# Two-layer modulated transformer with Winograd FFN, Fourier, neighbourhood and latent attention

A Trainium2 kernel in Tile, and a series of changes to it. Each change is traced through the code, then its result is given.

In ffn's products and in down, each matmul operand is split into a rounded F32R part and a remainder, and mm3 sums three products of the parts in PSUM. In ffn, each Mat forms a block of gate (g) or up (u) outputs from seven Winograd products: raw weights come by DMA through the ring `w32p`, whose `w32` tag has six slots, and are split into `whi` and `wlo` tiles of `wp`, eight slots per tag. ScalarE and VectorE combine the products into acts, held in four `ah` and four `al` slots of ap, and down multiplies acts by ffn_d weights and adds the gated result into xk. Between products, tick advances a generator, pump, that computes further modulation vectors one weight block at a time. The framework generates the semaphores from the reads and writes of each tile in code order, and a slot passes to the next tile of its tag once all accesses of the earlier tile are done.

## The inputs

The reference program's inputs, by name, type and shape:

~~~text
x: float32 [1, 512, 1024]
c: float32 [1, 1024]
ctx: float32 [1, 256, 1024]
c_ctx: float32 [1024]
ada_w: float32 [2, 1024, 9216]
ada_b: float32 [2, 9216]
norm_g: float32 [2, 3, 1024]
ffn_w_gate: float32 [2, 2, 1024, 2816]
ffn_w_up: float32 [2, 2, 1024, 2816]
ffn_w_down: float32 [2, 2, 2816, 1024]
ab_w_in: float32 [1, 1024, 2048]
ab_rpb: float32 [1, 8, 15, 31]
ab_w_out: float32 [1, 1024, 1024]
mla_w_in: float32 [1, 1024, 576]
mla_g_q: float32 [1, 384]
mla_g_kv: float32 [1, 128]
mla_w_uq: float32 [1, 384, 1536]
mla_w_uk: float32 [1, 128, 1024]
mla_w_uv: float32 [1, 128, 1024]
mla_w_o: float32 [1, 1024, 1024]
final_g: float32 [1024]
~~~

## The kernel

This version passes the check below. Parts that the changes do not touch are left out, as marked.

~~~python
from contextlib import ExitStack, contextmanager
import numpy as np
import concourse.bass as bass
import concourse.tile as tile
from concourse import mybir
from concourse.masks import make_identity
F32 = mybir.dt.float32
F32R = mybir.dt.float32r
AF = mybir.ActivationFunctionType
ALU = mybir.AluOpType
AX = mybir.AxisListType
P = 128
D = 1024
KD = D // P
SEQ = 512
CTX = 256
T = SEQ + CTX
FF = 2816
NF = FF // P
EPS = 1e-6
NEG = -1e30
LAT = (0, SEQ, 0)
CTXG = (SEQ, CTX, 1)
BOTH = (LAT, CTXG)
HALVES = ((0, 256, 0), (256, 256, 0))
NH = 260
NC = 130
def _program(tc, A, stages=None):
    nc = tc.nc
    es = ExitStack()
    PS = bass.MemoryType.PSUM
    def pool(name, bufs, stack=es, **kw):
        return stack.enter_context(tc.tile_pool(name=name, bufs=bufs, **kw))
# ... lines 34 to 40 left out
    def psum_scope(**tags):
        with ExitStack() as st:
            old = dict(psum)
            for tag, bufs in tags.items():
                psum[tag] = pool("ps_" + tag, bufs, st, space=PS)
            yield
            psum.clear()
            psum.update(old)
    def bgt():
        return psum["bg"].tile([P, 1024], F32, name="bg")
    def smt(tag="sm"):
        return psum[tag].tile([P, 512], F32, name=tag)
    ident = const.tile([P, P], F32, name="ident")
    make_identity(nc, ident)
    ones = const.tile([P, P], F32, name="ones")
    nc.vector.memset(ones, 1.0)
    eps = const.tile([P, 1], F32, name="eps")
    nc.vector.memset(eps, EPS)
    def cload(name, shape):
        t = const.tile(shape, F32, name="c_" + name)
        nc.scalar.dma_start(t, A[name])
        return t
# ... lines 63 to 68 left out
    sc = const.tile([P, KD, 2], F32, name="sc")
    nc.scalar.activation(sc, cond, AF.Silu)
    def make_sel(p):
        sel = p.tile([P, KD, 4, 32], F32R, name="sel")
        nc.vector.memset(sel.bitcast(F32), 0.0)
        for q in range(4):
            nc.scalar.copy(sel[:, :, q, 0:2], sc)
            nc.vector.tensor_tensor(sel[:, :, q, 2:4], sc, sel[:, :, q, 0:2].bitcast(F32), op=ALU.subtract)
        return sel
    onesel = const.tile([P, 2, 4, 32], F32R, name="onesel")
# ... lines 79 to 82 left out
    for k in range(KD):
        xk.append(const.tile([P, T], F32, name=f"x{k}"))
    def xload(k, g):
        sl = slice(g[0], g[0] + g[1])
        nc.sync.dma_start(xk[k][:, sl], A["xT"][k][:, sl])
    mod = [[const.tile([P, KD, 2], F32, name=f"mod{l}_{m}") for m in range(9)] for l in range(2)]
    amul = [[const.tile([P, KD, 2], F32, name=f"am{l}_{j}") for j in range(3)] for l in range(2)]
    def split(hi, lo, src, eng=None):
        nc.scalar.copy(hi, src)
        (eng or nc.vector).tensor_tensor(lo, src, hi.bitcast(F32), op=ALU.subtract)
    def wsplit(src, cols=512):
        hi = wp.tile([P, 512], F32R, name="whi")
        lo = wp.tile([P, 512], F32R, name="wlo")
        split(hi[:, :cols], lo[:, :cols], src)
        return hi, lo
    def wraw(src, ring=None):
        w = (ring or w32p).tile([P, 512], F32, name="w32")
        w = w[:, :src.shape[-1]]
        nc.sync.dma_start(w, src)
        return w
    def wload(src, ring=None):
        cols = src.shape[-1]
        out = []
        for c in range(0, cols, 512):
            n = min(512, cols - c)
            out.append(wsplit(wraw(src[:, c:c + n], ring), n))
        return out
    def wcols(w, c0, n=P):
        t, o = divmod(c0, 512)
        return [z[:, o:o + n] for z in w[t]]
    def mod_done(l, m):
        j, kind = divmod(m, 3)
        if kind == 1:
            nc.vector.scalar_tensor_tensor(amul[l][j], mod[l][m], 1.0, ng[:, 3 * l + j],
                                           op0=ALU.add, op1=ALU.mult)
        if kind == 2 and j != 1:
            nc.vector.tensor_scalar(mod[l][m], mod[l][m], 0.5, None, op0=ALU.mult)
    def mod_spread(l, m, ps, ncol, tpool, half=None):
        cols = 1024 if half is None else 512
        k0 = 4 * (half or 0)
        ks = slice(k0, k0 + cols // P)
        t = tpool.tile([P, cols], F32, name="gt", bufs=1)
        nc.vector.transpose(t, ps)
        tv = t.rearrange("p (n q j) -> p n q j", q=4, j=32)
        for q in range(4):
            r = slice(32 * q, 32 * q + 32)
            o = mod[l][m][r, ks]
            nc.vector.tensor_tensor(o, tv[r, :, q, 0:2], adab[r, l, m * KD + ks.start:m * KD + ks.stop, :],
                                    op=ALU.add)
            if ncol == 4:
                nc.vector.tensor_tensor(o, o, tv[r, :, q, 2:4], op=ALU.add)
        if half != 0:
            mod_done(l, m)
    def gemv_first(sel, tpool, ring):
        for m in (1, 0):
            ps = bgt()
            for k in range(KD):
                w = wload(A["ada_w"][0, k * P:(k + 1) * P, m * D:(m + 1) * D], ring=ring)
                xload(k, LAT if m == 1 else CTXG)
                st_ = sel[:, k].rearrange("p a b -> p (a b)")
                for half in range(2):
                    c = slice(half * 512, (half + 1) * 512)
                    nc.tensor.matmul(ps[:, c], st_, w[half][0], start=(k == 0), stop=False)
                    nc.tensor.matmul(ps[:, c], st_, w[half][1], start=False, stop=(k == KD - 1))
            mod_spread(0, m, ps, 4, tpool)
    def graw(src, p):
        w = p.tile([P, 512], F32, name="gw", bufs=2)
        nc.sync.dma_start(w, src)
        return w
    def gemv(l, m, acc_pool):
        for half in range(2):
            cols = slice(m * D + half * 512, m * D + (half + 1) * 512)
            acc = [acc_pool.tile([P, 512], F32, name=f"gacc{v}", bufs=1) for v in range(2)]
            for k in range(KD):
                w = graw(A["ada_w"][l, k * P:(k + 1) * P, cols], acc_pool)
                for v in range(2):
                    if k == 0:
                        nc.vector.tensor_scalar(acc[v], w, sc[:, k, v:v + 1], None, op0=ALU.mult)
                    else:
                        nc.vector.scalar_tensor_tensor(acc[v], w, sc[:, k, v:v + 1], acc[v],
                                                       op0=ALU.mult, op1=ALU.add)
                if k < KD - 1:
                    yield
            ps = smt("nr")
            for v in range(2):
                hi, lo = wsplit(acc[v])
                st_ = onesel[:, v].rearrange("p a b -> p (a b)")
                nc.tensor.matmul(ps, st_, hi, start=(v == 0), stop=False)
                nc.tensor.matmul(ps, st_, lo, start=False, stop=(v == 1))
            mod_spread(l, m, ps, 2, acc_pool, half)
            yield
    def gemv_pe(l, m, acc_pool, sel):
        for half in range(2):
            cols = slice(m * D + half * 512, m * D + (half + 1) * 512)
            ps = smt("nr")
            for k in range(KD):
                hi, lo = wsplit(graw(A["ada_w"][l, k * P:(k + 1) * P, cols], acc_pool))
                st_ = sel[:, k].rearrange("p a b -> p (a b)")
                nc.tensor.matmul(ps, st_, hi, start=(k == 0), stop=False)
                nc.tensor.matmul(ps, st_, lo, start=False, stop=(k == KD - 1))
                if k < KD - 1:
                    yield
            mod_spread(l, m, ps, 4, acc_pool, half)
            yield
    def rms_rows(srcs, n, dim, np_, adder=None, tag="sm"):
        adder = adder or nc.vector
        acc = np_.tile([P, 512], F32, name="acc", bufs=2)
        for i, s in enumerate(srcs):
            if i == 0:
                nc.scalar.activation(acc[:, :n], s, AF.Square)
            else:
                sq = np_.tile([P, 512], F32, name="sq", bufs=2)
# ... lines 195 to 200 left out
        st = tiny.tile([P, 12], F32, name="st")
# ... lines 202 to 209 left out
        dg = np_.tile([P, 512], F32, name="dg", bufs=1)
# ... lines 211 to 215 left out
    def norm(l, j, groups, hh, hl, np_):
        a = amul[l][j]
        sh = mod[l][3 * j]
        def one(t0, n, v, tag):
            with tc.high_priority(offset=400):
                pb = rms_rows([xk[k][:, t0:t0 + n] for k in range(KD)], n, D, np_, nc.gpsimd, tag)
            for k in range(KD):
                s = slice(t0, t0 + n)
                tmp = np_.tile([P, 512], F32, name="tmp", bufs=2)
                nc.vector.scalar_tensor_tensor(tmp[:, :n], xk[k][:, s], a[:, k, v:v + 1], pb[:, :n],
                                               op0=ALU.mult, op1=ALU.mult)
                hi, lo = hx(hh, k, t0, n), hx(hl, k, t0, n)
                nc.scalar.activation(hi, tmp[:, :n], AF.Identity, bias=sh[:, k, v:v + 1])
                nc.vector.scalar_tensor_tensor(lo, tmp[:, :n], sh[:, k, v:v + 1], hi.bitcast(F32),
                                               op0=ALU.add, op1=ALU.subtract)
        for i, (t0, n, v) in enumerate(groups):
            one(t0, n, v, "sm" if i else "nr")
    def mm3(out, whi, wlo, xhi, xlo, first=True, last=True, more=False):
        nc.tensor.matmul(out, whi, xhi, start=first, stop=False, skip_group_check=more)
        nc.tensor.matmul(out, whi, xlo, start=False, stop=False, skip_group_check=more)
        nc.tensor.matmul(out, wlo, xhi, start=False, stop=last, skip_group_check=more)
    def proj(outs, wts, hh, hl, groups, group_major=False):
        both = list(zip(outs, wts))
        if group_major:
            order = [(k, groups[0], b) for k in range(KD) for b in both]
            order += [(k, g, b) for g in groups[1:] for b in both for k in range(KD)]
        else:
            order = [(k, g, b) for k in range(KD) for g in groups for b in both]
        for k, (t0, n, v), (ps, w) in order:
            mm3(ps[:, t0:t0 + n], *wcols(w, k * P), hx(hh, k, t0, n), hx(hl, k, t0, n),
                k == 0, k == KD - 1)
    def down(acts, wts, gate, groups, ds=range(KD)):
        na = len(acts)
        for d in ds:
            pd = [smt() for _ in groups]
            for p, (t0, n, v) in zip(pd, groups):
                s = slice(t0, t0 + n)
                for i in range(na):
                    mm3(p[:, :n], *wcols(wts[i], d * P), acts[i][0][:, s], acts[i][1][:, s],
                        i == 0, i == na - 1)
                nc.vector.scalar_tensor_tensor(xk[d][:, s], p[:, :n], gate[:, d, v:v + 1], xk[d][:, s],
                                               op0=ALU.mult, op1=ALU.add)
    def hpool(stack):
        hp = [pool(f"hp{g}", 1, stack) for g in range(2)]
        out = []
        for z in "hl":
            out.append([[hp[g].tile([P, n], F32R, name=f"h{z}{g}{k}") for k in range(KD)]
                        for g, n in enumerate((SEQ, CTX))])
        return out
    def hx(h, k, t0, n):
        return h[0][k][:, t0:t0 + n] if t0 < SEQ else h[1][k][:, t0 - SEQ:t0 - SEQ + n]
    def wnorm(l, j, groups, nh, hp, cp, np_):
        a = amul[l][j]
        sh = mod[l][3 * j]
        B = {nm: ([hp.tile([P, nh], F32R, name=f"{nm}h{k}") for k in range(4)], [None] * 4)
             for nm in ("B11", "B21", "B22", "T1", "T2", "T3", "T4")}
        raw = {}
        def stage(name, k, kk, c0, c1, t0, v, pb, o=0):
            if (name, k) not in raw:
                raw[name, k] = (cp.tile([P, nh], F32, name="c") if name == "B21" else
                                hp.tile([P, nh], F32, name=f"r{name}{k}"))
            dst = raw[name, k][:, o:o + c1 - c0]
            nc.vector.scalar_tensor_tensor(dst, xk[kk][:, c0:c1], a[:, kk, v:v + 1], pb[:, c0 - t0:c1 - t0],
                                           op0=ALU.mult, op1=ALU.mult)
            nc.scalar.activation(dst, dst, AF.Identity, bias=sh[:, kk, v:v + 1])
        def block(name, k, src, home=None):
            tag = f"r{home}{k}" if home else f"{name}l{k}"
            B[name][1][k] = hp.tile([P, nh], F32R, name=f"{name}l{k}", tag=tag)
            split(B[name][0][k], B[name][1][k], raw[src, k])
        def sub(eng, k, dst, x, y):
            eng.tensor_tensor(raw[dst, k], raw[x, k], raw[y, k], op=ALU.subtract)
        def rms(t0, n, v, tag):
            with tc.high_priority(offset=400):
                return rms_rows([xk[k][:, t0:t0 + n] for k in range(KD)], n, D, np_, nc.gpsimd, tag)
        (t0, n, v), (t1, n1, v1) = groups
        pb = rms(t0, n, v, "nr")
        for h, nm in enumerate(("B11", "B21")):
            for k in range(4):
                stage(nm, k, 4 * h + k, 0, nh, 0, v, pb)
                block(nm, k, nm)
        if n > nh:
            for h, nm in enumerate(("B12", "B22")):
                for k in range(4):
                    stage(nm, k, 4 * h + k, nh, n, 0, v, pb)
        pb = rms(t1, n1, v1, "sm")
        for k in range(4):
            stage("B12", k, k, t1, t1 + n1, t1, v1, pb, t1 - nh)
            stage("B22", k, 4 + k, t1, t1 + n1, t1, v1, pb, t1 - nh)
            block("B22", k, "B22")
            sub(nc.vector, k, "B11", "B12", "B11")
            sub(nc.gpsimd, k, "B12", "B22", "B12")
            sub(nc.vector, k, "B22", "B22", "B11")
            block("T1", k, "B11")
        for k in range(4):
            sub(nc.gpsimd, k, "B21", "B21", "B22")
        for k in range(4):
            block("T2", k, "B22", "B11")
        for k in range(4):
            block("T3", k, "B12", "B22")
        for k in range(4):
            block("T4", k, "B21", "B12")
        return B
    def ffn(l, s, groups, parts, mods=(), first=False):
        n_all = sum(g[1] for g in groups)
        nh = n_all // 2
        np2 = NF // 2
        wi = 2 * l + s
        gate = mod[l][6 * s + 2]
        halves = (slice(0, nh), slice(nh, 2 * nh))
        with ExitStack() as st:
            if first:
                with ExitStack() as s0:
                    gemv_first(make_sel(pool("selp", 1, s0)), pool("g0", 1, s0), pool("ring", 14, s0))
            ap = pool("ap", 4, st, side="right")
            hp = pool("hp", 1, st)
            sp = pool("sp", 2, st)
            cp = pool("cp", 8, st)
            with ExitStack() as s0:
                B = wnorm(l, 2 * s, parts, nh, hp, cp, pool("np", 1, s0, side="right"))
            gs = ExitStack()
            if first:
                sel = make_sel(pool("selp", 1, gs, side="right"))
            gp = [pool("gp", 1, gs, side="right")]
            acts = {}
            def steps():
                if first:
                    yield from gemv_pe(l, 2, gp[0], sel)
                    gs.close()
                    gp[0] = pool("gp", 1, gs, side="right")
                for (l_, m_) in mods:
                    yield from gemv(l_, m_, gp[0])
            pump = steps()
            total = 2 * KD * (len(mods) + first)
            rate = total / (14.0 * (np2 - 2))
            done = [0.0]
            live = []
            def tick(n=1.0):
                if not live:
                    return
                done[0] += n * rate
                while done[0] >= 1:
                    next(pump, None)
                    done[0] -= 1
            class Mat:
                def __init__(self, kind, j, mate=None):
                    self.kind, self.j, self.mate = kind, j, mate
                    a11, a12 = self.load(0)
                    self.src = {1: a11, 2: a12, 3: a12, 6: a11}
                    self.xy = bgt()
                    self.X, self.Y = self.xy[:, 0:nh], self.xy[:, 512:512 + nh]
                    self.c, self.val, self.did = {}, {}, set()
                def load(self, i):
                    src = A["ffn_gu"][wi, self.kind, 2 * self.j + i]
                    return [wraw(src[:, t * 512:(t + 1) * 512]) for t in range(2)]
                def sums(self):
                    a21, a22 = self.load(1)
                    s1 = sp.tile([P, 512], F32, name="s")
                    nc.gpsimd.tensor_tensor(s1, a21, a22, op=ALU.add)
                    nc.gpsimd.tensor_tensor(a21, self.src[1], a21, op=ALU.subtract)
                    self.src.update({4: a22, 5: s1, 7: a21})
                def ctile(self):
                    return cp.tile([P, nh], F32, name="c")
                def product(self, p):
                    if p == 5:
                        self.sums()
                    w = [wsplit(self.src[p])]
                    if p == 5:
                        nc.gpsimd.tensor_tensor(self.src[6], self.src[5], self.src[6], op=ALU.subtract)
                    if {2, 5} <= self.did | {p} and p in (2, 5):
                        nc.gpsimd.tensor_tensor(self.src[3], self.src[3], self.src[6], op=ALU.subtract)
                    if p == 2:
                        self.Z = smt()[:, 0:nh]
                    out = {1: self.X, 5: self.Y, 2: self.Z if p == 2 else None, 6: self.X, 3: self.Y,
                           7: self.X, 4: self.X}[p]
                    hh, hl = B[{1: "B11", 2: "B21", 3: "B22", 4: "T4", 5: "T1", 6: "T2", 7: "T3"}[p]]
                    for k in range(4):
                        mm3(out, *wcols(w, k * P), hh[k], hl[k], k == 0 and p in (1, 2, 5), k == 3, p in (3, 4, 6, 7))
                    self.did.add(p)
                    if p in (1, 5, 6):
                        self.c[p] = self.ctile()
                        nc.scalar.copy(self.c[p], out)
                    if p == 2:
                        self.combine(0, 1, self.Z)
                    if p in (3, 6) and {3, 6} <= self.did:
                        self.combine(1, 6, self.Y)
                    if p == 7:
                        self.combine(3, 5, self.X)
                    if p == 4:
                        self.ready(2, self.X)
                    tick()
                def combine(self, q, p, ps):
                    nc.vector.tensor_tensor(self.c[p], ps, self.c[p], op=ALU.add)
                    self.ready(q, self.c[p])
                def ready(self, q, v):
                    if self.kind == 0:
                        g = v if q != 2 else self.ctile()
                        nc.scalar.activation(g, v, AF.Silu)
                        self.val[q] = g
                        return
                    i = 2 * self.j + q // 2
                    if i not in acts:
                        acts[i] = (ap.tile([P, T], F32R, name="ah"), ap.tile([P, T], F32R, name="al"))
                    ah, al = [t[:, halves[q % 2]] for t in acts[i]]
                    a32 = self.mate.val[q]
                    nc.vector.tensor_tensor(a32, a32, v, op=ALU.mult)
                    split(ah, al, a32)
            def dw(fs):
                out = [[] for _ in fs]
                for t in range(2):
                    for o, i in zip(out, fs):
                        o.append(wsplit(wraw(A["ffn_d"][wi, i][:, t * 512:(t + 1) * 512])))
                return out
            def D_(fs):
                down([acts[i] for i in fs], dw(fs), gate, groups)
                for i in fs:
                    del acts[i]
            g = Mat(0, 0)
            u = Mat(1, 0, g)
            for ps in ((1, 2), (5, 6, 3), (7,), (4,)):
                for m in (g, u):
                    for p in ps:
                        m.product(p)
            prev = None
            live.append(1)
            for j in range(1, np2):
                g = Mat(0, j)
                g.product(1)
                if prev:
                    prev.product(4)
                g.product(5)
                for p in (2, 6, 3, 7):
                    g.product(p)
                u = Mat(1, j, g)
                u.product(1)
                g.product(4)
                if j % 2 == 0 and j < np2 - 1:
                    D_(range(2 * j - 4, 2 * j))
                for p in (5, 2, 6, 3, 7):
                    u.product(p)
                prev = u
            for _ in pump:
                pass
            gs.close()
            fs = list(range(2 * (np2 - 3), NF))
            D_(fs[:2])
            u.product(4)
            ws = dw(fs[2:])
            for g_ in parts:
                down([acts[i] for i in fs[2:]], ws, gate, (g_,))
    def fnet():
        dq = [[dram.tile([P, T], F32, name=f"dq{c}_{i}") for i in range(2)] for c in range(4)]
        dk = [[dram.tile([P, T], F32, name=f"dk{c}_{i}") for i in range(2)] for c in range(4)]
        st = ExitStack()
        ap = pool("ap", 4, st, side="right")
        vst = ExitStack()
        a_acts = []
        with ExitStack() as s1:
            np_ = pool("np", 1, s1)
            hh, hl = hpool(s1)
            norm(0, 1, BOTH, hh, hl, np_)
            with ExitStack() as s2:
                tb = pool("tb", 1, s2)
                ft = pool("ft", 1, s2)
                qp = pool("qp", 1, s2)
                cdh = tb.tile([P, 256], F32R, name="cdh")
                cdl = tb.tile([P, 256], F32R, name="cdl")
                cnh = tb.tile([P, 4, 2, NH], F32R, name="cnh")
                cnl = tb.tile([P, 4, 2, NH], F32R, name="cnl")
                cch = tb.tile([P, 2, 2, NC], F32R, name="cch")
                ccl = tb.tile([P, 2, 2, NC], F32R, name="ccl")
                def tload(hi, lo, src):
                    cols = src.shape[-1]
                    for c in range(0, cols, 416):
                        z = slice(c, min(c + 416, cols))
                        split(hi[:, z], lo[:, z], wraw(src[:, z]), nc.gpsimd)
                def tables():
                    tload(cdh, cdl, A["t_cd"])
                    tload(cnh.rearrange("p t a b -> p (t a b)"), cnl.rearrange("p t a b -> p (t a b)"), A["t_cn"])
                    tload(cch.rearrange("p t a b -> p (t a b)"), ccl.rearrange("p t a b -> p (t a b)"), A["t_cc"])
                def project(cs, group_major=False):
                    w = [wload(A["ab_in"][c]) for c in cs]
                    p = [bgt() for _ in cs]
                    proj(p, w, hh, hl, BOTH, group_major)
                    return p
                def qk(c, which, pq=None):
                    if pq is None:
                        pq, = project([4 + 4 * which + c])
                    qh = qp.tile([P, T], F32R, name="qh")
                    ql = qp.tile([P, T], F32R, name="ql")
                    if which == 0:
# ... lines 506 to 508 left out
                        for i, t in enumerate((qh, ql)):
# ... lines 510 to 512 left out
                            nc.gpsimd.dma_start(dq[c][i][:, 448:768], tb_[:, 448:768])
                    else:
                        split(qh, ql, pq[:, :T])
                        for i, t in enumerate((qh, ql)):
                            nc.gpsimd.dma_start(dk[c][i], t.bitcast(F32))
                def fourier(pu):
                    uh = ft.tile([P, T], F32R, name="uh")
                    ul = ft.tile([P, T], F32R, name="ul")
                    split(uh, ul, pu[:, :T])
                    ah = ap.tile([P, T], F32R, name="ah")
                    al = ap.tile([P, T], F32R, name="al")
                    for (base, nt, ch, cl, m, half) in ((0, 4, cnh, cnl, NH, 260), (SEQ, 2, cch, ccl, NC, 129)):
                        abh = ft.tile([P, 1024], F32R, name="abh")
                        abl = ft.tile([P, 1024], F32R, name="abl")
# ... lines 527 to 540 left out
                        qs = np_.tile([P, 512], F32, name="tmp", bufs=2)
                        nc.scalar.copy(qs[:, :m], pq[1][:, 0:m])
                        n = nt * P
                        a32 = np_.tile([P, 512], F32, name="sq", bufs=2)
                        nc.vector.tensor_tensor(a32[:, 0:half], pq[0][:, 0:half], qs[:, 0:half], op=ALU.subtract)
                        rv = slice(259, 7, -1) if base == 0 else slice(127, 0, -1)
                        nc.vector.tensor_tensor(a32[:, half:n], pq[0][:, rv], qs[:, rv], op=ALU.add)
                        split(ah[:, base:base + n], al[:, base:base + n], a32[:, :n])
                    a_acts.append((ah, al))
                for g in range(4):
                    pq = None
                    if g == 0:
                        pu, pq = project([0, 4], True)
                        tables()
                    else:
                        pu, = project([g])
                    fourier(pu)
                    qk(g, 0, pq)
                    qk(g, 1)
            vp = pool("vp", 1, vst, side="right")
            V = vp.tile([P, 6, 8, P], F32R, name="V")
            for half in range(2):
                wv = [wload(A["ab_v"][half, kk]) for kk in range(2)]
                for tp2 in range(3):
                    pv = smt()
# ... lines 566 to 576 left out
    def na(state):
        st, ap, a_acts, vst, V, dq, dk = state
        gate = mod[0][5]
        with ExitStack() as s3:
            kp = pool("kp", 3, s3)
            np2 = pool("np2", 3, s3)
            pp = pool("pp", 2, s3)
            op = pool("op", 1, s3)
            lo_h, hi_h = slice(0, 64), slice(64, 128)
            def stacks(c, e):
                hs = slice(64 * e, 64 * e + 64)
                q = kp.tile([P, T], F32R, name="qs")
                qb = q.bitcast(F32)
                nc.sync.dma_start(qb[hs], dq[c][0][hs])
                nc.sync.dma_start(qb[hi_h if e == 0 else lo_h], dq[c][1][hs])
                kt = kp.tile([P, T], F32R, name="kd")
                kb = kt.bitcast(F32)
                nc.sync.dma_start(kb[lo_h], dk[c][0][hs])
                nc.sync.dma_start(kb[hi_h], dk[c][0][hs])
                return q, kt
            def head(h, qs, qr, kd, kl, dst, o32):
                bt = np2.tile([P, 2, 256], F32, name="bt", bufs=2)
                nc.sync.dma_start(bt, A["na_bias"][h])
                pTh = pp.tile([P, 4, 512], F32R, name="pTh")
                pTl = pp.tile([P, 4, 512], F32R, name="pTl")
                kdc = kd[:, 0:SEQ].rearrange("p (c b) -> p c b", b=P)
                klc = kl[:, 0:SEQ].rearrange("p (c b) -> p c b", b=P)
                for b in range(4):
                    cs = slice(b, b + 2) if b < 3 else slice(0, 4, 3)
                    bs = slice(b * P, (b + 1) * P)
                    ps = smt("ss")
# ... lines 608 to 611 left out
                    s = np2.tile([P, 256], F32, name="s")
                    bias = bt[:, 0 if b < 3 else 1, :]
                    if b == 1:
                        nc.vector.tensor_tensor(s.rearrange("p (a b) -> p a b", b=P)[:, ::-1, :],
                                                ps[:, 0:256].rearrange("p (a b) -> p a b", b=P),
                                                bias.rearrange("p (a b) -> p a b", b=P), op=ALU.add)
                    else:
                        nc.vector.tensor_tensor(s, ps[:, 0:256], bias, op=ALU.add)
                    t = tiny.tile([P, 8], F32, name="t8")
# ... lines 621 to 623 left out
                    p = np2.tile([P, 512], F32, name="p")
# ... lines 625 to 629 left out
                    dg = np2.tile([P, P], F32, name="dg")
# ... lines 631 to 642 left out
                t = tiny.tile([P, 8], F32, name="t8")
                nc.vector.tensor_reduce(t[:, 0:2], ps.rearrange("p (b k) -> p b k", b=2), op=ALU.max, axis=AX.X,
                                        negate=True)
                p = np2.tile([P, 512], F32, name="p")
# ... lines 647 to 652 left out
                for b in range(2):
                    dg = np2.tile([P, P], F32, name="dg")
# ... lines 655 to 658 left out
                ch = pp.tile([P, 512], F32R, name="ch", bufs=1)
                cl = pp.tile([P, 512], F32R, name="cl", bufs=1)
# ... lines 661 to 664 left out
                for pt_ in (pTh, pTl):
                    ptv = pt_.rearrange("p s (a b) -> p s a b", b=P)
                    seq.append((pov[:, 0:4:3, :], V[:, 0, h, :], ptv[:, 0, 0:4:3, :]))
                    seq.append((po[:, 0:256], V[:, 1, h, :], pt_[:, 1, 0:256]))
                    seq.append((po[:, 128:384], V[:, 2, h, :], pt_[:, 0, 128:384]))
                    seq.append((po[:, 256:512], V[:, 3, h, :], pt_[:, 1, 256:512]))
                for i, (o, lh, rh) in enumerate(seq):
                    nc.tensor.matmul(o, lh, rh, start=(i == 0), stop=(i == len(seq) - 1))
                ot = op.tile([P, 512], F32, name="ot")
# ... lines 674 to 681 left out
                ot = op.tile([P, 512], F32, name="ot")
                nc.scalar.copy(ot[dst, 0:256], po[64:128, 0:256])
                nc.vector.tensor_tensor(o32[dst, SEQ:T], po[0:64, 0:256], ot[dst, 0:256], op=ALU.add)
            def na_pair(c):
                kl = kp.tile([P, T], F32R, name="kl", bufs=2)
                o32 = op.tile([P, T], F32, name="o32")
                for e in range(2):
                    q, kt = stacks(c, e)
                    if e == 0:
                        nc.sync.dma_start(kl.bitcast(F32), dk[c][1])
                    hs = slice(64 * e, 64 * e + 64)
                    head(2 * c + e, q, hs, kt, kl, hs, o32)
                return o32
            def oact(o32):
                ah = ap.tile([P, T], F32R, name="ah")
                al = ap.tile([P, T], F32R, name="al")
                split(ah, al, o32)
                return ah, al
            def dwt(f0):
                return [wload(A["ab_out"][f0 + i]) for i in range(2)]
# ... lines 702 to 718 left out
    def mla():
# ... lines 720 to 722 left out
        with ExitStack() as st:
            ap = pool("ap", 3, st, side="right")
            cp = pool("cp", 1, st, side="right")
            kvh = cp.tile([P, T], F32R, name="kvh")
            kvl = cp.tile([P, T], F32R, name="kvl")
            krh = cp.tile([P, T], F32R, name="krh")
            krl = cp.tile([P, T], F32R, name="krl")
            cth = cp.tile([P, 6, P], F32R, name="cth")
            ctl = cp.tile([P, 6, P], F32R, name="ctl")
            sq_ = ExitStack()
            rp_ = pool("rcp", 1, sq_, side="right")
            cqh = [rp_.tile([P, SEQ], F32R, name=f"cqh{i}") for i in range(3)]
            cql = [rp_.tile([P, SEQ], F32R, name=f"cql{i}") for i in range(3)]
            cos = rp_.tile([P, SEQ], F32, name="cos")
            sin = rp_.tile([P, SEQ], F32, name="sin")
            nc.scalar.dma_start(cos, A["t_cos"])
            nc.scalar.dma_start(sin, A["t_sin"])
            def rope(dst, src, tp):
                shf = tp.tile([P, SEQ], F32, name="shf", bufs=1)
                nc.vector.stream_shuffle(shf, src, [*range(16, 32), *range(16)])
                nc.vector.tensor_tensor(shf, shf, sin, op=ALU.mult)
                nc.vector.tensor_tensor(dst, src, cos, op=ALU.mult)
                nc.vector.tensor_tensor(dst, dst, shf, op=ALU.add)
            with ExitStack() as s1:
# ... lines 747 to 750 left out
                def zproj(cs, grps):
                    w = [wload(A["mla_in"][c]) for c in cs]
                    p = [bgt() for _ in cs]
                    proj(p, w, hh, hl, grps)
                    return p
                p = zproj([0, 1], (LAT,))
                zq = [zp.tile([P, SEQ], F32, name=f"zq{i}") for i in range(3)]
# ... lines 758 to 761 left out
                for i in range(3):
                    tmp = np_.tile([P, 512], F32, name="tmp", bufs=2)
# ... lines 764 to 766 left out
                kv32 = zp.tile([P, T], F32, name="kv32")
                nc.scalar.copy(kv32, pkv[:, :T])
                pr, = zproj([4], BOTH)
                zr = zp.tile([P, T], F32, name="zr")
# ... lines 771 to 777 left out
                kr32 = zp.tile([P, SEQ], F32, name="kr32")
# ... lines 779 to 789 left out
            with ExitStack() as s2:
                qp = pool("qp", 1, s2)
                def queries(c):
# ... lines 793 to 800 left out
                    qnh = qp.tile([P, 1024], F32R, name="qnh")
                    qnl = qp.tile([P, 1024], F32R, name="qnl")
# ... lines 803 to 808 left out
                    zr_ = qp.tile([P, SEQ], F32, name="zr_")
                    nc.scalar.copy(zr_, pr_)
                    r32 = qp.tile([P, SEQ], F32, name="r32")
                    rope(r32, zr_, qp)
                    qre = qa.tile([P, SEQ], F32R, name=f"qre{c}")
                    qro = qa.tile([P, SEQ], F32R, name=f"qro{c}")
# ... lines 815 to 818 left out
                    qph = qa.tile([P, 1024], F32R, name=f"qph{c}")
                    qpl = qa.tile([P, 1024], F32R, name=f"qpl{c}")
# ... lines 821 to 830 left out
            def attend(c):
                w = wraw(A["mla_ukv"][c][:, 256:512])
                uvh = up.tile([P, 256], F32R, name="uvh")
                uvl = up.tile([P, 256], F32R, name="uvl")
# ... lines 835 to 837 left out
                for e in range(2):
                    qr = hi_h if e else lo_h
                    qs = qro if e else qre
                    ah = ap.tile([P, SEQ], F32R, name="ah")
                    al = ap.tile([P, SEQ], F32R, name="al")
                    for hb in range(2):
                        pTh = pp.tile([P, 6, 256], F32R, name="pTh")
                        pTl = pp.tile([P, 6, 256], F32R, name="pTl")
                        for b2 in range(2):
# ... lines 847 to 859 left out
                            t = tiny.tile([P, 8], F32, name="t8")
                            nc.vector.tensor_reduce(t[:, 0:1], ps[:, :T], op=ALU.max, axis=AX.X)
                            nc.vector.tensor_scalar(t[:, 1:2], t[:, 0:1], -scale, None, op0=ALU.mult)
                            p = bp.tile([P, T], F32, name="p")
# ... lines 864 to 866 left out
                            dg = bp.tile([P, P], F32, name="dg")
# ... lines 868 to 879 left out
                        oh = bp.tile([P, 256], F32R, name="oh")
                        ol = bp.tile([P, 256], F32R, name="ol")
# ... lines 882 to 897 left out
    def final():
        with ExitStack() as st:
            np_ = pool("np", 1, st)
            fp = pool("fp", 4, st)
            for (t0, n, v) in HALVES:
                sl = slice(t0, t0 + n)
                pb = rms_rows([xk[k][:, sl] for k in range(KD)], n, D, np_, nc.gpsimd, "sm" if t0 else "nr")
                for k in range(KD):
                    o = fp.tile([P, 512], F32, name="o")
                    nc.vector.scalar_tensor_tensor(o[:, :n], xk[k][:, sl], fg[:, k:k + 1], pb[:, :n],
                                                   op0=ALU.mult, op1=ALU.mult)
                    nc.sync.dma_start(A["out"][k][:, sl], o[:, :n])
# ... lines 910 to 941 left out
def _perm(a):
    return a.reshape(8, 64, -1).transpose(1, 0, 2).reshape(512, -1)
# ... lines 944 to 989 left out
def _colunits(w):
    r, c = w.shape
    return w.reshape(r // P, P, c // P, P).transpose(2, 1, 0, 3).reshape(c // P, P, r)
def _layout(i):
    A = {}
# ... lines 995 to 1027 left out
def kernel(**inputs):
    import concourse.bacc as bacc
    from concourse.bass_utils import run_bass_kernel_spmd
    arrays = _layout(inputs)
    nc = bacc.Bacc("TRN2", target_bir_lowering=False, num_devices=1)
    A = {n: nc.dram_tensor("in_" + n, a.shape, F32, kind="ExternalInput").ap() for n, a in arrays.items()}
    A["out"] = nc.dram_tensor("out", (KD, P, SEQ), F32, kind="ExternalOutput").ap()
    with tile.TileContext(nc) as tc:
        _program(tc, A)
    r = run_bass_kernel_spmd(nc, [{"in_" + n: a for n, a in arrays.items()}], core_ids=[0])
    o = r.results[0]["out"].reshape(D, SEQ).T.reshape(64, 8, D).transpose(1, 0, 2).reshape(1, SEQ, D)
    return np.ascontiguousarray(o)
~~~

## The check

Each version is built for the chip and then run in the instruction-level simulator with its race detector on. The run must end, and the outputs must be finite and agree with the reference within bounds. A version can fail by a data race (a PSUM bank conflict among them), a semaphore race, a deadlock, NaN or inf, wrong values, a read of memory that it has not written, or a refusal by the build. The simulator fills memory that was never written with NaN and refuses most reads of bytes that still belong to an earlier tile. Tile gives a tile its slot at its first write; tiles of one tag take their slots in the order in which the code first writes them, while other ready work may be reordered; a deadlock over slots is found when the kernel is built.

## Change 1, to the kernel above

~~~diff
--- before.py
+++ after.py
@@ -145,16 +145,12 @@
                     nc.tensor.matmul(ps[:, c], st_, w[half][0], start=(k == 0), stop=False)
                     nc.tensor.matmul(ps[:, c], st_, w[half][1], start=False, stop=(k == KD - 1))
             mod_spread(0, m, ps, 4, tpool)
-    def graw(src, p):
-        w = p.tile([P, 512], F32, name="gw", bufs=2)
-        nc.sync.dma_start(w, src)
-        return w
     def gemv(l, m, acc_pool):
         for half in range(2):
             cols = slice(m * D + half * 512, m * D + (half + 1) * 512)
             acc = [acc_pool.tile([P, 512], F32, name=f"gacc{v}", bufs=1) for v in range(2)]
             for k in range(KD):
-                w = graw(A["ada_w"][l, k * P:(k + 1) * P, cols], acc_pool)
+                w = wraw(A["ada_w"][l, k * P:(k + 1) * P, cols])
                 for v in range(2):
                     if k == 0:
                         nc.vector.tensor_scalar(acc[v], w, sc[:, k, v:v + 1], None, op0=ALU.mult)
@@ -176,7 +172,7 @@
             cols = slice(m * D + half * 512, m * D + (half + 1) * 512)
             ps = smt("nr")
             for k in range(KD):
-                hi, lo = wsplit(graw(A["ada_w"][l, k * P:(k + 1) * P, cols], acc_pool))
+                (hi, lo), = wload(A["ada_w"][l, k * P:(k + 1) * P, cols])
                 st_ = sel[:, k].rearrange("p a b -> p (a b)")
                 nc.tensor.matmul(ps, st_, hi, start=(k == 0), stop=False)
                 nc.tensor.matmul(ps, st_, lo, start=False, stop=(k == KD - 1))
@@ -348,10 +344,7 @@
             total = 2 * KD * (len(mods) + first)
             rate = total / (14.0 * (np2 - 2))
             done = [0.0]
-            live = []
             def tick(n=1.0):
-                if not live:
-                    return
                 done[0] += n * rate
                 while done[0] >= 1:
                     next(pump, None)
@@ -419,16 +412,17 @@
                     a32 = self.mate.val[q]
                     nc.vector.tensor_tensor(a32, a32, v, op=ALU.mult)
                     split(ah, al, a32)
-            def dw(fs):
-                out = [[] for _ in fs]
+            def dw(j):
+                out = [[], []]
                 for t in range(2):
-                    for o, i in zip(out, fs):
-                        o.append(wsplit(wraw(A["ffn_d"][wi, i][:, t * 512:(t + 1) * 512])))
+                    for e in range(2):
+                        out[e].append(wsplit(wraw(A["ffn_d"][wi, 2 * j + e][:, t * 512:(t + 1) * 512])))
                 return out
-            def D_(fs):
-                down([acts[i] for i in fs], dw(fs), gate, groups)
-                for i in fs:
-                    del acts[i]
+            def pair(j):
+                return [acts[2 * j], acts[2 * j + 1]]
+            def D_(j):
+                down(pair(j), dw(j), gate, groups)
+                del acts[2 * j], acts[2 * j + 1]
             g = Mat(0, 0)
             u = Mat(1, 0, g)
             for ps in ((1, 2), (5, 6, 3), (7,), (4,)):
@@ -436,7 +430,6 @@
                     for p in ps:
                         m.product(p)
             prev = None
-            live.append(1)
             for j in range(1, np2):
                 g = Mat(0, j)
                 g.product(1)
@@ -448,20 +441,28 @@
                 u = Mat(1, j, g)
                 u.product(1)
                 g.product(4)
-                if j % 2 == 0 and j < np2 - 1:
-                    D_(range(2 * j - 4, 2 * j))
+                if first and j == 2:
+                    D_(0)
+                if j < np2 - 1 and not (first and j == 1):
+                    D_(j - 1)
+                for p in (6, 3, 7):
+                    g.product(p)
+                u = Mat(1, j, g)
+                u.product(1)
+                g.product(4)
                 for p in (5, 2, 6, 3, 7):
                     u.product(p)
                 prev = u
             for _ in pump:
                 pass
             gs.close()
-            fs = list(range(2 * (np2 - 3), NF))
-            D_(fs[:2])
+            ws = dw(np2 - 2)
+            down(pair(np2 - 2), ws, gate, parts[:1], range(0, 4))
             u.product(4)
-            ws = dw(fs[2:])
-            for g_ in parts:
-                down([acts[i] for i in fs[2:]], ws, gate, (g_,))
+            down(pair(np2 - 2), ws, gate, parts[:1], range(4, 8))
+            ws2 = dw(np2 - 1)
+            down(pair(np2 - 1), ws2, gate, parts[:1])
+            down(pair(np2 - 2) + pair(np2 - 1), ws + ws2, gate, parts[1:])
     def fnet():
         dq = [[dram.tile([P, T], F32, name=f"dq{c}_{i}") for i in range(2)] for c in range(4)]
         dk = [[dram.tile([P, T], F32, name=f"dk{c}_{i}") for i in range(2)] for c in range(4)]
~~~

It routes gemv and gemv_pe weights through the w32 ring, drops the live guard in tick, makes D_ reduce one pair, reworks the tail, and adds product calls and another `u = Mat(1, j, g)` to the loop. Two things are to be checked: whether each product of g and u enters its X, Y or Z once per j, and whether w32 slots suffice with pump steps running during the first two Mats.

The new loop body runs `for p in (2, 6, 3, 7):` and later `for p in (6, 3, 7):` on the same g, and `g.product(4)` twice. Only p in (1, 2, 5) restarts its region, so X takes 6, 7 and 4 twice and Y takes 3 twice. Those values would be wrong, but slots are settled at build, and the first two Mats come earlier.

With M = len(mods) + first, rate is 16M/126. Seven products count 112M/126, under M; eight count 128M/126, over M. With first, M is at least 1 and pump starts in gemv_pe, so the eighth, `u.product(5)`, always runs a pump step; for some M the fifth, `g.product(5)`, does too. At either, Mat.src holds six `w32` tiles: g's four with u's a11 and a12, or g's a21 and a22 with u's four. gemv_pe's load needs a seventh.

Each held tile awaits a later product's split. That split's `whi` is first written after gemv_pe's own `whi`, whose copy reads the weight that has no slot. Nothing is released, and the build deadlocks.

Verdict: it deadlocks.

Result: the version deadlocked.

~~~text
DeadlockException: Deadlock detected!
Tile w32_900 (needed by I-901, InstDMACopy from kernel.py::101) is waiting for a slot of tag 'w32' (without tag= or offset=, a tile's tag is its name) of pool 'w32p' (bufs=6); all of that tag's slots are held by w32_760, w32_762, w32_765, w32_767, w32_873, w32_875.
If the tiles on a line above must be live at the same time, raise bufs= for their tag or give some of them another tag.
  line 1036, in kernel: with tile.TileContext(nc) as tc:
~~~

## Change 2, to the kernel above

~~~diff
--- before.py
+++ after.py
@@ -345,14 +345,13 @@
                 for (l_, m_) in mods:
                     yield from gemv(l_, m_, gp[0])
             pump = steps()
-            total = 2 * KD * (len(mods) + first)
-            rate = total / (14.0 * (np2 - 2))
+            rate = 2 * KD * len(mods) / (14.0 * (np2 - 1 - first))
             done = [0.0]
             live = []
-            def tick(n=1.0):
+            def tick(j):
                 if not live:
                     return
-                done[0] += n * rate
+                done[0] += 2 * KD / 13.0 if first and j == 1 else rate
                 while done[0] >= 1:
                     next(pump, None)
                     done[0] -= 1
@@ -402,7 +401,8 @@
                         self.combine(3, 5, self.X)
                     if p == 4:
                         self.ready(2, self.X)
-                    tick()
+                    tick(self.j)
+                    dstep(2 if first and self.j == 2 else 1)
                 def combine(self, q, p, ps):
                     nc.vector.tensor_tensor(self.c[p], ps, self.c[p], op=ALU.add)
                     self.ready(q, self.c[p])
@@ -425,10 +425,21 @@
                     for o, i in zip(out, fs):
                         o.append(wsplit(wraw(A["ffn_d"][wi, i][:, t * 512:(t + 1) * 512])))
                 return out
-            def D_(fs):
-                down([acts[i] for i in fs], dw(fs), gate, groups)
+            def dsteps(fs):
+                ws = [[] for _ in fs]
+                for t in range(2):
+                    for w, i in zip(ws, fs):
+                        w.append(wsplit(wraw(A["ffn_d"][wi, i][:, t * 512:(t + 1) * 512])))
+                    for d in range(4 * t, 4 * t + 4):
+                        down([acts[i] for i in fs], ws, gate, groups, (d,))
+                        yield
                 for i in fs:
                     del acts[i]
+            queue = []
+            def dstep(n):
+                for _ in range(n):
+                    while queue and next(queue[0], 0) == 0:
+                        queue.pop(0)
             g = Mat(0, 0)
             u = Mat(1, 0, g)
             for ps in ((1, 2), (5, 6, 3), (7,), (4,)):
@@ -438,30 +449,34 @@
             prev = None
             live.append(1)
             for j in range(1, np2):
+                if first and j == 2:
+                    queue.append(dsteps((0, 1)))
                 g = Mat(0, j)
                 g.product(1)
                 if prev:
                     prev.product(4)
                 g.product(5)
+                if j < np2 - 1 and not (first and j == 1):
+                    queue.append(dsteps((2 * j - 2, 2 * j - 1)))
                 for p in (2, 6, 3, 7):
                     g.product(p)
                 u = Mat(1, j, g)
                 u.product(1)
                 g.product(4)
-                if j % 2 == 0 and j < np2 - 1:
-                    D_(range(2 * j - 4, 2 * j))
                 for p in (5, 2, 6, 3, 7):
                     u.product(p)
                 prev = u
             for _ in pump:
                 pass
             gs.close()
-            fs = list(range(2 * (np2 - 3), NF))
-            D_(fs[:2])
+            fs = range(2 * (np2 - 2), NF)
+            ws = dw(fs[:2])
+            down([acts[i] for i in fs[:2]], ws[:2], gate, parts[:1], range(0, 4))
             u.product(4)
-            ws = dw(fs[2:])
-            for g_ in parts:
-                down([acts[i] for i in fs[2:]], ws, gate, (g_,))
+            down([acts[i] for i in fs[:2]], ws[:2], gate, parts[:1], range(4, 8))
+            ws += dw(fs[2:])
+            down([acts[i] for i in fs[2:]], ws[2:], gate, parts[:1])
+            down([acts[i] for i in fs], ws, gate, parts[1:])
     def fnet():
         dq = [[dram.tile([P, T], F32, name=f"dq{c}_{i}") for i in range(2)] for c in range(4)]
         dk = [[dram.tile([P, T], F32, name=f"dk{c}_{i}") for i in range(2)] for c in range(4)]
~~~

It replaces D_ with dsteps generators advanced after each product, gives the first gate its own pump rate, and splits the last reductions by part. Two things are to be checked: whether gemv_pe has written all of mod[0][2] before the first queued down reads gate, and whether each dsteps finishes with its ah/al and whi/wlo tiles before later first writes need those slots.

gemv_pe yields eight times per half, so its second mod_spread is traced in the sixteenth `next(pump, None)`. With first and j = 1, prev is None and 13 products run, each adding `2 * KD / 13.0`. The double nearest 16/13 lies above it and the partial sums are exact, so the count reaches 16 there. `dsteps((0, 1))` is queued at j = 2, so its reads of gate follow all those writes.

A dsteps makes eight down calls. Eleven products of the same j follow the append after `g.product(5)`, and d = 7 is traced after `u.product(2)`, when that pair and acts[2 * j] fill three of four ap slots. With first, acts 0 to 3 fill all four; at j = 2 the double steps end the first pair on `g.product(6)` and the second on `g.product(4)`, before `u.product(2)` takes a slot.

A running dsteps keeps two `whi` and a product one. At the tail `dw(fs[:2])` keeps four, `u.product(4)` borrows a fifth, and `dw(fs[2:])` then makes eight, exactly the slots of `wp`.

Verdict: it passes the check.

Result: the version passed the check.

## Change 3, on top of change 2

~~~diff
--- before.py
+++ after.py
@@ -264,11 +264,12 @@
         return out
     def hx(h, k, t0, n):
         return h[0][k][:, t0:t0 + n] if t0 < SEQ else h[1][k][:, t0 - SEQ:t0 - SEQ + n]
-    def wnorm(l, j, groups, nh, hp, cp, np_):
+    def wblocks(nh, hp):
+        return {nm: ([hp.tile([P, nh], F32R, name=f"{nm}h{k}") for k in range(4)], [None] * 4)
+                for nm in ("B11", "B21", "B22", "T1", "T2", "T3", "T4")}
+    def wnorm(l, j, groups, nh, B, hp, cp, np_):
         a = amul[l][j]
         sh = mod[l][3 * j]
-        B = {nm: ([hp.tile([P, nh], F32R, name=f"{nm}h{k}") for k in range(4)], [None] * 4)
-             for nm in ("B11", "B21", "B22", "T1", "T2", "T3", "T4")}
         raw = {}
         def stage(name, k, kk, c0, c1, t0, v, pb, o=0):
             if (name, k) not in raw:
@@ -298,6 +299,7 @@
                 for k in range(4):
                     stage(nm, k, 4 * h + k, nh, n, 0, v, pb)
         pb = rms(t1, n1, v1, "sm")
+        yield
         for k in range(4):
             stage("B12", k, k, t1, t1 + n1, t1, v1, pb, t1 - nh)
             stage("B22", k, 4 + k, t1, t1 + n1, t1, v1, pb, t1 - nh)
@@ -308,13 +310,11 @@
             block("T1", k, "B11")
         for k in range(4):
             sub(nc.gpsimd, k, "B21", "B21", "B22")
-        for k in range(4):
-            block("T2", k, "B22", "B11")
-        for k in range(4):
-            block("T3", k, "B12", "B22")
-        for k in range(4):
-            block("T4", k, "B21", "B12")
-        return B
+        yield
+        for name, src, home in (("T2", "B22", "B11"), ("T3", "B12", "B22"), ("T4", "B21", "B12")):
+            for k in range(4):
+                block(name, k, src, home)
+            yield
     def ffn(l, s, groups, parts, mods=(), first=False):
         n_all = sum(g[1] for g in groups)
         nh = n_all // 2
@@ -330,8 +330,10 @@
             hp = pool("hp", 1, st)
             sp = pool("sp", 2, st)
             cp = pool("cp", 8, st)
+            B = wblocks(nh, hp)
             with ExitStack() as s0:
-                B = wnorm(l, 2 * s, parts, nh, hp, cp, pool("np", 1, s0, side="right"))
+                prep = wnorm(l, 2 * s, parts, nh, B, hp, cp, pool("np", 1, s0, side="right"))
+                next(prep)
             gs = ExitStack()
             if first:
                 sel = make_sel(pool("selp", 1, gs, side="right"))
@@ -374,10 +376,10 @@
                     self.src.update({4: a22, 5: s1, 7: a21})
                 def ctile(self):
                     return cp.tile([P, nh], F32, name="c")
-                def product(self, p):
+                def product(self, p, w=None):
                     if p == 5:
                         self.sums()
-                    w = [wsplit(self.src[p])]
+                    w = [w or wsplit(self.src[p])]
                     if p == 5:
                         nc.gpsimd.tensor_tensor(self.src[6], self.src[5], self.src[6], op=ALU.subtract)
                     if {2, 5} <= self.did | {p} and p in (2, 5):
@@ -442,10 +444,12 @@
                         queue.pop(0)
             g = Mat(0, 0)
             u = Mat(1, 0, g)
-            for ps in ((1, 2), (5, 6, 3), (7,), (4,)):
-                for m in (g, u):
-                    for p in ps:
-                        m.product(p)
+            for step in ("g1", "g2", "u1", "u2", "", "g5", "g3", "", "g6", "u5", "u3", "u6", "", "g7", "u7", "",
+                         "g4", "u4"):
+                if step:
+                    (g if step[0] == "g" else u).product(int(step[1]))
+                else:
+                    next(prep)
             prev = None
             live.append(1)
             for j in range(1, np2):
~~~

It turns wnorm into a generator whose later stages run between the first two Mats' products, with block tiles declared in wblocks and np closed after the first next(prep). Two things are to be checked: whether cp's eight c slots cover the raw B21 tiles held until T4 plus those Mats' c tiles, and whether each product's block in B is written by an earlier next(prep).

Four raw B21 tiles take c slots first and are last read by T4's split. `g.product(1)` and `u.product(1)` bring the count to six, and ready in u's product 2 ends both, leaving four. The copies of g5, g6, u5 and u6 then add one each, so u6 takes the eighth slot; its ready ends both c[6] tiles. Products 7 reuse c[5] and end both. T4 ends B21 before g4 takes a tile. The count never passes eight.

The first `next(prep)` writes B11 and B21 for products 1 and 2. The second writes B22 and T1, and g5 and g3 follow it. The third writes T2, ahead of g6, u5, u3 and u6. The fourth writes T3 for the two products 7, the fifth T4 for the two products 4. Every hl[k] is thus a written tile. T2's lo tiles take the slots of raw B11, last read in the second stage; T3 and T4 take those of raw B22 and B12, each last read one stage earlier.

Verdict: it passes the check.

Result: the version passed the check.
